# A change to a kernel

A Trainium2 kernel in raw Bass. Each change is traced through the code before it is run; then its result is given, and at the end why.

## The inputs

From the reference program:

~~~python
D_MODEL = 1024
BATCH = 1
SEQ = 512
DEPTH = 1
PLE_DIM = 256
D_CONV = 512
CONV_A_WIDTH = 3
N_HEADS = 4
HEAD_K = 128
HEAD_V = 128
D_DN_K = N_HEADS * HEAD_K
D_DN_V = N_HEADS * HEAD_V
CONV_DN_WIDTH = 3
CHUNK = 64
D_FF = 4 * D_MODEL
EPS = 1e-6
SPLITS = (D_CONV, D_CONV, D_CONV, 2 * D_DN_K + D_DN_V, D_DN_V,
          N_HEADS, N_HEADS, N_HEADS, N_HEADS, D_MODEL, D_MODEL)
D_IN_PROJ = sum(SPLITS)
kernel_name = "hybrid_gated_conv_deltanet_encoder_block"
_drawn_inputs = setup_inputs
def setup_inputs(seed: int = 0) -> dict:
    key = jax.random.key(seed)
    ks = jax.random.split(key, 24)
    L = DEPTH
    f32 = jnp.float32
    def dense(k, fan_in, fan_out):
        return jax.random.normal(k, (L, fan_in, fan_out), f32) * fan_in ** -0.5
    def gain(k, n):
        return 1.0 + 0.02 * jax.random.normal(k, (L, n), f32)
    a_log_f = jnp.log(jax.random.uniform(ks[5], (L, N_HEADS), f32, 1.0, 16.0))
    a_log_b = jnp.log(jax.random.uniform(ks[6], (L, N_HEADS), f32, 1.0, 16.0))
    def dt_bias(k):
        u = jax.random.uniform(k, (L, N_HEADS), f32)
        dt = jnp.exp(u * (jnp.log(0.1) - jnp.log(0.001)) + jnp.log(0.001))
        return dt + jnp.log(-jnp.expm1(-dt))
    return {
        "x": jax.random.normal(ks[0], (BATCH, SEQ, D_MODEL), f32),
        "p": jax.random.normal(ks[1], (DEPTH, BATCH, SEQ, PLE_DIM), f32),
        "g_mix": gain(ks[2], D_MODEL),
        "w_in": dense(ks[3], D_MODEL, D_IN_PROJ),
        "conv_a": jax.random.normal(ks[4], (L, CONV_A_WIDTH, D_CONV), f32) * CONV_A_WIDTH ** -0.5,
        "conv_qkv": jax.random.normal(ks[7], (L, CONV_DN_WIDTH, 2 * D_DN_K + D_DN_V), f32) * CONV_DN_WIDTH ** -0.5,
        "a_log_f": a_log_f,
        "a_log_b": a_log_b,
        "dt_bias_f": dt_bias(ks[8]),
        "dt_bias_b": dt_bias(ks[9]),
        "g_dn_norm": gain(ks[10], HEAD_V),
        "w_a_out": dense(ks[11], D_CONV, D_MODEL),
        "w_dn_out": dense(ks[12], D_DN_V, D_MODEL),
        "w_o": dense(ks[13], D_MODEL, D_MODEL),
        "g_ffn": gain(ks[14], D_MODEL),
        "w_ff1": dense(ks[15], D_MODEL, D_FF),
        "w_ff2": dense(ks[16], D_FF, D_MODEL),
        "g_ple": gain(ks[17], D_MODEL),
        "w_ple_gate": dense(ks[18], D_MODEL, D_MODEL),
        "w_ple_proj": dense(ks[19], PLE_DIM, D_MODEL),
        "g_final": 1.0 + 0.02 * jax.random.normal(ks[20], (D_MODEL,), f32),
    }
def setup_inputs(seed=0):
    import zlib
    import numpy as np
    out = dict(_drawn_inputs(seed))
    spreads = {}
    factors = {'g_mix': 2.929,
     'a_log_f': 24.317,
     'g_dn_norm': 35.199,
     'g_ffn': 13.674,
     'g_ple': 200.0,
     'g_final': 25.949,
     'dt_bias_f': 51.32,
     'w_ple_gate': 24.48,
     'p': 8.0,
     'w_ple_proj': 8.0}
    for name, (base, spread) in spreads.items():
        noise = np.random.default_rng([zlib.crc32(name.encode()), seed]).standard_normal(out[name].shape)
        drawn = base * np.exp(spread * noise) if base else spread * noise
        out[name] = __import__('jax').numpy.asarray(drawn.astype(out[name].dtype))
    for name, factor in factors.items():
        out[name] = (out[name] * factor).astype(out[name].dtype)
    return out
~~~

## The kernel

This version passes the check below. Parts that the changes do not touch are left out, as marked.

~~~python
from contextlib import ExitStack
import numpy as np
import concourse.bass as bass
from concourse import mybir
ALU = mybir.AluOpType
ACT = mybir.ActivationFunctionType
F32 = mybir.dt.float32
F32R = mybir.dt.float32r
BF16 = mybir.dt.bfloat16
P = 128
TOK = 512
D = 1024
KD = D // P
H = 4
NC = TOK // P
LEVELS = 7
D_FF = 4 * D
EPS = 1e-6
DIRS = 2
SLAB = 2048
UNITS = 16
S_PP = 0
S_K, S_Q, S_V = 1, 3, 5
S_BXC = 7
S_WA = 13
S_GA = 15
S_Z = 19
S_GD = 21
S_WD = 25
S_WO = 27
S_FF = 31
FF_GROUPS = 4
FF_SLABS = 8
S_PG = S_FF + FF_GROUPS * FF_SLABS
N_SLABS = S_PG + 4
RING = 2
HI_PARTS, LO_PARTS = 2, 4
SQ = 3
C_GMIX, C_GFFN, C_GPLE, C_GFIN = 0, 8, 16, 24
C_CONVA = 32
C_CONVQ = C_CONVA + 12
C_GDN = C_CONVQ + 36
C_ALOG = C_GDN + 1
C_DTB = C_ALOG + 8
C_PARITY = C_DTB + 8
C_PICK = C_PARITY + 2 * LEVELS
C_W16 = C_PICK + H * H
N_COLS = C_W16 + KD * 16
def tiles_of(s):
    if s in (S_WA, S_WA + 1, S_WD, S_WD + 1):
        return 4
    return 8 if s == S_PP else 2
def first_tile(s):
    return sum(tiles_of(r) for r in range(s))
ORDER = [c for n in range(NC // 2) for c in (n, NC - 1 - n)]
DELTA = {}
def _put(unit, *what):
    DELTA.setdefault(unit, []).append(what)
# ... lines 59 to 80 left out
                           (7, "write", 0), (9, "write", 1)):
        _put(_b + _at, _what, _n, _d)
def chunk_of(n, d):
    return n if d == 0 else NC - 1 - n
def pair(n, d):
    return DIRS * n + d + 1
def added(r, k):
    return sum(KD - 2 + (q in (1, 2)) for q in range(r)) + max(k, 1)
def level(i, l):
    return i * LEVELS + l + 1
def upper(i, l):
    return i * (LEVELS - 1) + l
def encoder_block(nc, x_t, p_t, stream, cols_in, masks_in, levels_in, out, ple_kept):
    with ExitStack() as ctx:
        def sb(name, shape, dt=F32):
            return ctx.enter_context(nc.sbuf_tensor(name, shape, dt))
        def sem(name):
            return ctx.enter_context(nc.semaphore(name))
        raw = sb("raw", [P, RING, SLAB])
        w_hi = sb("w_hi", [P, RING, SLAB], F32R)
        w_lo = sb("w_lo", [P, RING, SLAB], F32R)
        act_hi = sb("act_hi", [P, KD, TOK], F32R)
        act_lo = sb("act_lo", [P, KD, TOK], F32R)
        cols = sb("cols", [P, N_COLS])
# ... lines 105 to 117 left out
        norm_t = sb("norm_t", [P, 6, NC * H])
        KB = 256
        arena_stack = ExitStack()
        arena = arena_stack.enter_context(nc.sbuf_tensor("arena", [P, 118 * KB], F32))
        def carve(start_kb, *shape):
            flat = arena[:, start_kb * KB:start_kb * KB + int(np.prod(shape))]
            names = " ".join(f"a{i}" for i in range(len(shape)))
            sizes = {f"a{i}": shape[i] for i in range(1, len(shape))}
            return flat.rearrange(f"p ({names}) -> p {names}", **sizes) if len(shape) > 1 else flat
# ... lines 127 to 172 left out
        h_t = carve(64, KD, TOK)
        relu_t = carve(80, 2, TOK)
        hid_f = carve(84, 2, TOK)
        rb = carve(88, TOK)
        acc = carve(90, TOK)
        sq_t = carve(92, SQ, TOK)
        ple = carve(32, KD, TOK)
        sig_p = carve(48, 2, TOK)
# ... lines 181 to 190 left out
        ident, incl_f, incl_b, strict_f, strict_b, ones = (masks[:, i, :] for i in range(6))
# ... lines 192 to 195 left out
        dense = ctx.enter_context(nc.psum_tensor("dense", [P, 4, TOK], F32))
        extra = ctx.enter_context(nc.psum_tensor("extra", [P, 4, TOK], F32))
        cols_in_s, masks_in_s, levels_in_s = sem("cols_landed"), sem("masks_landed"), sem("levels_landed")
        x_in_s = [sem(f"x_landed{i}") for i in range(4)]
        x2_in_s, p_in_s, out_s = sem("x_again_landed"), sem("p_landed"), sem("out_stored")
        raw_s = [sem(f"raw_landed{i}") for i in range(RING)]
        hi_s, lo_s, tile_s = sem("w_hi_made"), sem("w_lo_made"), sem("tile_done")
        read_s = [sem(f"tile_read{i}") for i in range(4)]
        sq_s, acc_s, sqsum_s = sem("square_made"), sem("square_added"), sem("squares_summed")
        ms_s, root_s, col_s = sem("mean_made"), sem("root_made"), sem("rstd_made")
        rbps_s, rb_s = sem("rstd_spread"), sem("rstd_copied")
# ... lines 207 to 229 left out
        hp_s = sem("ple_added")
        hh_s, hf_s, hl_s = sem("hid_hi_made"), sem("hid_squared"), sem("hid_lo_made")
        ph_s, pl_s, gp_s = sem("p_hi_made"), sem("p_lo_made"), sem("ple_gate")
        spill_s, ple_in_s = sem("ple_stored"), sem("ple_landed")
        gain_s, fin_s, finp_s = sem("final_gain"), sem("final_made"), sem("final_made_by_pool")
# ... lines 235 to 237 left out
        assert FF_T0 % 4 == 0 and FF_SLABS % RING == 0
        def bank(u):
            return dense[:, u % 4, :]
        def split_view(t, s, nk=KD):
            return t[:, s % RING, :].rearrange("p (k n) -> p k n", k=nk)
        def conv_col(i, tap):
            at = C_CONVQ + tap * 3 * H + (i + H if i < H else i - H if i < 2 * H else i)
            return cols[:, at:at + 1]
        def over_heads(m):
            return m.unsqueeze(1).broadcast_to([P, H, P])
        def heads_of(flat):
            return flat.rearrange("p (h n) -> p h n", h=H)
        def part(t, slot, q, parts):
            return t[:, slot, q * SLAB // parts:(q + 1) * SLAB // parts]
        def scan_banks(n, d):
            return (0, 1) if n > 0 and d == 0 else (2, 3)
        def slot_of(n, d):
            return d if n > 0 else 0
        def wait_read(eng, u):
            eng.wait_ge(read_s[u % 4], u // 4 + 1)
        def tile_ends(s, j):
            nk = UNITS // tiles_of(s)
            return j // nk if j % nk == nk - 1 else None
        block = ctx.enter_context(nc.Block())
        @block.sync
        def _(sp):
            sp.dma_start(p_in, p_t).then_inc(p_in_s, 16)
            sp.dma_start(raw[:, 0, :], stream[0]).then_inc(raw_s[0], 16)
            for i in range(4):
                sp.dma_start(x_in[:, 2 * i:2 * i + 2, :], x_t[:, 2 * i:2 * i + 2, :]).then_inc(x_in_s[i], 16)
            sp.dma_start(masks[:], masks_in).then_inc(masks_in_s, 16)
            sp.dma_start(raw[:, 1, :], stream[1]).then_inc(raw_s[1], 16)
            sp.dma_start(cols[:], cols_in).then_inc(cols_in_s, 16)
            sp.dma_start(lmask[:], levels_in).then_inc(levels_in_s, 16)
            def slab_pair(i):
                for r in range(RING):
                    sp.wait_ge(lo_s, i * (RING * LO_PARTS) + LO_PARTS * (r + 1 - RING))
                    sp.dma_start(raw[:, r, :], stream[bass.ds(i * RING + r, 1)].rearrange("s p n -> p (s n)"))\
                      .then_inc(raw_s[r], 16)
            before_x = S_WD // RING + 1
            with sp.Fori(1, before_x) as i:
                slab_pair(i)
            sp.wait_ge(otr_s, H)
            sp.dma_start(h_t, x_t).then_inc(x2_in_s, 16)
            with sp.Fori(before_x, N_SLABS // RING) as i:
                slab_pair(i)
            for s in range(N_SLABS // RING * RING, N_SLABS):
                sp.wait_ge(lo_s, LO_PARTS * (s + 1 - RING))
                sp.dma_start(raw[:, s % RING, :], stream[s]).then_inc(raw_s[s % RING], 16)
            for done, count, at, n in ((fin_s, 2, 0, 2), (finp_s, 1, 5, 1), (fin_s, 4, 2, 2), (finp_s, 2, 6, 1),
                                       (fin_s, 5, 4, 1), (finp_s, 3, 7, 1)):
                sp.wait_ge(done, count)
                sp.dma_start(out[:, at:at + n, :], h_t[:, at:at + n, :]).then_inc(out_s, 16)
            sp.wait_ge(out_s, 16 * 6)
            sp.wait_ge(spill_s, 32)
        @block.tensor
        def _(pe):
            mm = nc.tensor.matmul
            def three(o, wh, wl, ah, al, first, last):
                mm(o, wh, ah, start=first, stop=False)
                mm(o, wh, al, start=False, stop=False)
                return mm(o, wl, ah, start=False, stop=last)
            def unit(s, j, src):
# ... lines 301 to 303 left out
                if j == 0:
                    pe.wait_ge(hi_s, HI_PARTS * (s + 1))
                    pe.wait_ge(lo_s, LO_PARTS * (s + 1))
                u = first_tile(s) + m
                if k == 0 and u >= 4:
                    pe.wait_ge(read_s[u % 4], u // 4)
                ah, al = src
                last = three(bank(u), wh[:, k, m * P:(m + 1) * P], wl[:, k, m * P:(m + 1) * P],
                             ah[:, k, :], al[:, k, :], k == 0, k == nk - 1)
                if k == nk - 1:
                    last.then_inc(tile_s, 1)
            def norm_total(r, a, sq):
                alone = r in (0, 3)
                pe.wait_ge(acc_s, added(r, KD - 1 - alone))
                for c in range(NC):
                    ins = mm(extra[:, c, 0:1], a[:, c * P:(c + 1) * P], ones[:, 0:1], start=True, stop=not alone)
                if alone:
                    pe.wait_ge(sq_s, (r + 1) * KD)
                    for c in range(NC):
                        ins = mm(extra[:, c, 0:1], sq[:, (KD - 1) % SQ, c * P:(c + 1) * P], ones[:, 0:1],
                                 start=False, stop=True)
                ins.then_inc(sqsum_s, 1)
            def norm_spread(r):
                pe.wait_ge(col_s, r + 1)
                for c in range(NC):
                    last = mm(extra[:, 0, c * P:(c + 1) * P], norm_t[:, 3, c:c + 1].broadcast_to([P, P]), ident,
                              start=True, stop=True)
                last.then_inc(rbps_s, 1)
            def small_projection():
                pe.wait_ge(w16h_s, 1)
                pe.wait_ge(w16l_s, 1)
                wh = w16_hi[:].rearrange("p (k n) -> p k n", k=KD)
                wl = w16_lo[:].rearrange("p (k n) -> p k n", k=KD)
                for k in range(KD):
                    last = three(extra[0:16, 1, :], wh[:, k, :], wl[:, k, :], act_hi[:, k, :], act_lo[:, k, :],
                                 k == 0, k == KD - 1)
                last.then_inc(ba_s, 1)
            def turn_projection():
                pe.wait_ge(bat_s, 1)
                for c in range(NC):
                    last = nc.tensor.transpose(extra[:, 1, 16 * c:16 * c + 16], ba_t[0:16, c * P:(c + 1) * P],
                                               ident[0:16, 0:16])
                last.then_inc(batr_s, 1)
            def gate_sums():
                pe.wait_ge(g_s, 1)
                for q, lhs in enumerate((incl, strict, (ones, ones))):
                    for d in range(DIRS):
                        at = (q * DIRS + d) * NC * H
                        last = mm(extra[:, 1, at:at + NC * H].rearrange("p (c h) -> p c h", c=NC),
                                  lhs[d], gate[:, :, d * H:(d + 1) * H], start=True, stop=True)
                last.then_inc(gsum_s, 1)
            def square_sums(h):
                if h == 0:
                    pe.wait_ge(kcopy_s, 4)
                pe.wait_ge(qsquare_s, h + 1)
                mm(extra[0:H, 3, :], cols[:, C_PICK + H * h:C_PICK + H * (h + 1)], sq_q[:, h % 2, :],
                   start=h == 0, stop=h == H - 1).then_inc(ss_s, 1)
            def turn_squares():
                pe.wait_ge(qrow_s, 1)
                for c in range(NC):
                    last = nc.tensor.transpose(extra[:, 3, c * H:(c + 1) * H], q_rows[0:H, c * P:(c + 1) * P],
                                               ident[0:H, 0:H])
                last.then_inc(qturn_s, 1)
# ... lines 367 to 380 left out
            def qkv_aux(i):
                h = i % H
                if i < H:
                    to_tokens(i, k_t, h)
                elif i < 2 * H:
                    square_sums(h)
                else:
                    to_tokens(i - H, v_t, h)
            def heads(o, lhs, rhs):
                for h in range(H):
                    last = mm(o[:, h * P:(h + 1) * P], lhs(h), rhs(h), start=True, stop=True)
                return last
            def decay_sums(i):
                pe.wait_ge(gm_s, i + 1)
                pe.wait_ge(gb_s, i + 1)
                if i == 0:
                    pe.wait_ge(nf_s, KD)
                else:
                    pe.wait_ge(vm_s, upper(i - 1, LEVELS - 1))
                mm(extra[:, 0, :], strict[0], gate_f.rearrange("p h n -> p (h n)"), start=True, stop=False)
                mm(extra[:, 0, :], strict[1], gate_b.rearrange("p h n -> p (h n)"), start=False, stop=True)\
                    .then_inc(dsum_s, 1)
# ... lines 403 to 416 left out
            def level_ax(i, l):
                pe.wait_ge(y_s, upper(i, l))
                if l == 1:
                    pe.wait_ge(p_s, i + 1)
                else:
                    pe.wait_ge(vm_s, upper(i, l - 1))
                heads(extra[:, 0, :], lambda h: a_t[:, h, :], lambda h: y[:, h, :]).then_inc(v_s, 1)
            def level_xax(i, l):
                pe.wait_ge(vm_s, upper(i, l))
                pe.wait_ge(z_s, upper(i, l))
                pe.wait_ge(xt_s, level(i, l - 1))
                heads(extra[:, 1, :], lambda h: z_t[:, h, :], lambda h: ax[:, h, :]).then_inc(xvx_s, 1)
            def turn(i, l):
                pe.wait_ge(xu_s, level(i, l))
                src = inv_t[:, ORDER[i]] if l == 0 else inv
                for h in range(H):
                    last = nc.tensor.transpose(extra[:, 1, h * P:(h + 1) * P], src[:, h, :], ident)
                last.then_inc(turn_s, 1)
            def scan_read(n, d):
                t = slice(chunk_of(n, d) * P, (chunk_of(n, d) + 1) * P)
                b_r, b_o = scan_banks(n, d)
                pe.wait_ge(st_s, pair(n - 1, d))
                pe.wait_ge(oadd_s, pair(n - 1, d))
                if (n, d) == (1, 0):
                    pe.wait_ge(xt_s, level(NC - 1, LEVELS - 1))
                heads(extra[:, b_r, :], lambda h: k_t[:, h, t], lambda h: state[:, d, h, :])
                heads(extra[:, b_o, :], lambda h: q_t[:, h, t], lambda h: state[:, d, h, :]).then_inc(sread_s, 1)
            def scan_solve(n, d):
                pe.wait_ge(trix_s, pair(n, d))
                if n > 0:
                    pe.wait_ge(r_s, pair(n - 1, d))
                elif d == 0:
                    pe.wait_ge(vcopy_s, 4)
                else:
                    pe.wait_ge(st_s, pair(0, 0))
                heads(extra[:, scan_banks(n, d)[0], :], lambda h: tri_x[slot_of(n, d)][:, h, :],
                      lambda h: r_buf[:, d, h, :] if n > 0 else v_tok[:, chunk_of(n, d), h, :]).then_inc(xr_s, 1)
# ... lines 454 to 467 left out
            def delta(what, *at):
                if what in ("decay", "kk", "qk", "ax", "xax", "turn", "read", "solve", "write"):
                    {"decay": decay_sums, "kk": lambda i: products(i, 0), "qk": lambda i: products(i, 1),
                     "ax": level_ax, "xax": level_xax, "turn": turn, "read": scan_read, "solve": scan_solve,
                     "write": scan_write}[what](*at)
# ... lines 473 to 516 left out
            def ff_group(i, first):
                for b in range(FF_SLABS):
                    pe.wait_ge(hi_s, i * (HI_PARTS * FF_SLABS) + HI_PARTS * (S_FF + b + 1))
                    pe.wait_ge(lo_s, i * (LO_PARTS * FF_SLABS) + LO_PARTS * (S_FF + b + 1))
                    wh, wl = split_view(w_hi, S_FF + b), split_view(w_lo, S_FF + b)
                    ah, al = f_src if b < FF_SLABS // 2 else hid_src
                    for m in range(2):
                        u = 2 * b + m
                        pe.wait_ge(read_s[u % 4], i * 4 + (FF_T0 + u) // 4)
                        for k in range(KD):
                            if first and u == 0:
                                pe.wait_ge(nhi_s, 2 * KD + k + 1)
                                pe.wait_ge(nlo_s, KD // 2 + KD + k + 1)
                            if u == FF_SLABS:
                                pe.wait_ge(hh_s, i * 8 + (k + 1))
                                pe.wait_ge(hl_s, i * 8 + (k + 1))
                            last = three(bank(u), wh[:, k, m * P:(m + 1) * P], wl[:, k, m * P:(m + 1) * P],
                                         ah[:, k, :], al[:, k, :], k == 0, k == KD - 1)
                        last.then_inc(tile_s, 1)
                        if first and u == 0:
                            norm_total(1, acc, sq_t)
                        if first and u == 1:
                            norm_spread(1)
            ff_group(0, True)
            with pe.Fori(1, FF_GROUPS) as i:
                ff_group(i, False)
            for s in range(S_PG, N_SLABS):
                for j in range(UNITS):
                    if s == S_PG and j < KD:
                        pe.wait_ge(nhi_s, 3 * KD + j + 1)
                        pe.wait_ge(nlo_s, KD // 2 + 2 * KD + j + 1)
                    unit(s, j, n_src)
                    if (s, j) == (S_PG, 7):
                        norm_total(2, acc, sq_t)
                    if (s, j) == (S_PG, 12):
                        norm_spread(2)
            norm_total(3, acc, sq_t)
            norm_spread(3)
        @block.scalar
        def _(act):
            A = nc.scalar.activation
            def split_hi(s, q):
                if q == 0:
                    act.wait_ge(raw_s[s % RING], 16 * (s // RING + 1))
                    if s >= RING:
                        act.wait_ge(tile_s, first_tile(s - RING + 1))
                A(part(w_hi, s % RING, q, HI_PARTS), part(raw, s % RING, q, HI_PARTS), ACT.Copy).then_inc(hi_s, 1)
            def square(r, k, sq, src):
                if k >= SQ:
                    act.wait_ge(acc_s, added(r, k - SQ))
                elif r > 1:
                    act.wait_ge(sqsum_s, r)
                A(sq[:, k % SQ, :], src, ACT.Square).then_inc(sq_s, 1)
            def norm_root(r):
                act.wait_ge(ms_s, r + 1)
                A(norm_t[:, 1, 0:NC], norm_t[:, 0, 0:NC], ACT.Sqrt).then_inc(root_s, 1)
            def norm_copy(r):
                act.wait_ge(rbps_s, r + 1)
                A(rb, extra[:, 0, :], ACT.Copy).then_inc(rb_s, 1)
            def qkv_tile(i):
                u = first_tile(S_K) + i
                act.wait_ge(tile_s, u + 1)
                A(conv_t[:, i % 2, :], bank(u), ACT.Copy, scale=conv_col(i, 1)).then_inc(tap_s, 1)
                wait_read(act, u)
                to = (k_t, q_t, v_t)[i // H][:, i % H, :]
                A(to, conv_t[:, i % 2, :], ACT.Silu).then_inc(silu_s, 1)
                if H <= i < 2 * H:
                    h = i - H
                    act.wait_ge(silu_s, i + 1)
                    if h > 1:
                        act.wait_ge(ss_s, h - 1)
                    A(sq_q[:, h % 2, :], to, ACT.Square).then_inc(qsquare_s, 1)
            def delta(what, i, l=0):
                if what == "gates" and l == 1:
# ... lines 591 to 679 left out
            def keep(k):
                act.wait_ge(tile_s, k + 1)
                A(ple_out[k // 4][:, k % 4, :], bank(k), ACT.Copy).then_inc(read_s[k % 4], 1)
                if k % 4 == 3:
                    for u in range(k - 3, k + 1):
                        wait_read(act, u)
                    act.dma_start(ple_kept[:, k - 3:k + 1, :], ple_out[k // 4]).then_inc(spill_s, 16)
# ... lines 687 to 745 left out
            def ff_group(i, first, last):
                for b in range(FF_SLABS):
                    r = (S_FF + b + 1) % RING
                    act.wait_ge(raw_s[r], i * (16 * FF_SLABS // RING) + 16 * ((S_FF + b + 1) // RING + 1))
                    act.wait_ge(tile_s, i * 16 + (FF_T0 + 2 * b))
                    for q in range(HI_PARTS):
                        A(part(w_hi, r, q, HI_PARTS), part(raw, r, q, HI_PARTS), ACT.Copy).then_inc(hi_s, 1)
                    if first and b == 0:
                        norm_root(1)
                        norm_copy(1)
                    if b < FF_SLABS // 2:
                        for m in range(2):
                            u = 2 * b + m
                            act.wait_ge(read_s[u % 4], i * 4 + ((FF_T0 + u) // 4 + 1))
                            if not first:
                                act.wait_ge(tile_s, i * 16 + FF_T0)
                            A(hid_hi[:, 2 * b + m, :], relu_t[:, m, :], ACT.Square).then_inc(hh_s, 1)
                            if not first or b > 0:
                                act.wait_ge(hl_s, i * 8 + (2 * b + m - 1))
                            A(hid_f[:, m, :], relu_t[:, m, :], ACT.Square).then_inc(hf_s, 1)
                    elif last:
                        for m in range(2):
                            u = 2 * b + m
                            k = u - 8
                            act.wait_ge(read_s[u % 4], i * 4 + ((FF_T0 + u) // 4 + 1))
                            A(act_hi[:, k, :], h_t[:, k, :], ACT.Copy, scale=cols[:, C_GPLE + k:C_GPLE + k + 1])\
                                .then_inc(nhi_s, 1)
                            square(2, k, sq_t, h_t[:, k, :])
# ... lines 774 to 776 left out
            ff_group(FF_GROUPS - 1, False, True)
            act.wait_ge(tile_s, first_tile(S_PG))
            act.wait_ge(spill_s, 32)
            act.dma_start(ple, ple_kept).then_inc(ple_in_s, 16)
            norm_root(2)
            for q in range(HI_PARTS):
                split_hi(S_PG + 1, q)
            norm_copy(2)
            for s in range(S_PG, N_SLABS):
                if S_PG < s < N_SLABS - 1:
                    for q in range(HI_PARTS):
                        split_hi(s + 1, q)
                for m in range(2):
                    i = 2 * (s - S_PG) + m
                    wait_read(act, first_tile(s) + m)
                    A(sig_p[:, m, :], sig_p[:, m, :], ACT.Sigmoid).then_inc(gp_s, 1)
                    act.wait_ge(hp_s, i + 1)
                    square(3, i, sq_t, h_t[:, i, :])
            norm_root(3)
            act.wait_ge(sq_s, 4 * KD)
            for k in range(5, KD):
                A(h_t[:, k, :], h_t[:, k, :], ACT.Copy, scale=cols[:, C_GFIN + k:C_GFIN + k + 1]).then_inc(gain_s, 1)
            norm_copy(3)
        @block.vector
        def _(dve):
            V = nc.vector
            steps = [0]
            def link(ins):
                steps[0] += 1
                ins.then_inc(dv_s, 1)
                dve.wait_ge(dv_s, steps[0])
            def split_lo(s, q):
                dve.wait_ge(hi_s, HI_PARTS * s + q * HI_PARTS // LO_PARTS + 1)
                V.tensor_tensor(part(w_lo, s % RING, q, LO_PARTS), part(raw, s % RING, q, LO_PARTS),
                                part(w_hi, s % RING, q, LO_PARTS).bitcast(F32), ALU.subtract).then_inc(lo_s, 1)
            def rsqrt_steps(x, root, t, to):
                link(V.reciprocal(root, root))
                link(V.tensor_tensor(t, root, root, ALU.mult))
                link(V.scalar_tensor_tensor(t, t, -0.5, x, ALU.mult, ALU.mult))
                return V.scalar_tensor_tensor(to, t, 1.5, root, ALU.add, ALU.mult)
            def norm_rstd(r):
                dve.wait_ge(sqsum_s, r + 1)
                V.tensor_scalar(norm_t[:, 0, 0:NC], extra[:, :, 0:1].rearrange("p c o -> p (c o)"), 1.0 / D, EPS,
                                ALU.mult, ALU.add).then_inc(ms_s, 1)
                dve.wait_ge(root_s, r + 1)
                x, root, t, to = (norm_t[:, i, 0:NC] for i in range(4))
                rsqrt_steps(x, root, t, to).then_inc(col_s, 1)
            def qkv_tile(i):
                u = first_tile(S_K) + i
                dve.wait_ge(tap_s, i + 1)
                c = conv_t[:, i % 2, :]
                link(V.scalar_tensor_tensor(c[:, 1:TOK], bank(u)[:, 0:TOK - 1], conv_col(i, 0), c[:, 1:TOK],
                                            ALU.mult, ALU.add))
                V.scalar_tensor_tensor(c[:, 0:TOK - 1], bank(u)[:, 1:TOK], conv_col(i, 2), c[:, 0:TOK - 1],
                                       ALU.mult, ALU.add).then_inc(read_s[u % 4], 1)
            def merged_lo(i):
                dve.wait_ge(nhi_s, KD + i + 1)
                V.tensor_tensor(act_lo[:, i, :], mg_f[:, i % 2, :], act_hi[:, i, :].bitcast(F32), ALU.subtract)\
                    .then_inc(nlo_s, 1)
            def finish_tile(s, m):
# ... lines 837 to 839 left out
                elif s < S_WA:
                    g, what = divmod(s - S_BXC, 3)
                    i = 2 * g + m
                    if what == 1:
                        dve.wait_ge(tile_s, u + 1)
                        wait_read(dve, first_tile(s - 1) + m)
                        V.tensor_tensor(bx[:, m, :], b_sb[:, m, :], bank(u), ALU.mult).then_inc(read_s[u % 4], 1)
                        wait_read(dve, u)
                        if g:
# ... lines 849 to 889 left out
            def spread(col):
                return col.unsqueeze(2).broadcast_to([P, col.shape[1], P])
            def norm_lo(k):
                dve.wait_ge(nhi_s, k + 1)
                V.tensor_tensor(act_lo[:, k, :], n_f[:, k % 4, :], act_hi[:, k, :].bitcast(F32), ALU.subtract)\
                    .then_inc(nlo_s, 1)
# ... lines 896 to 942 left out
            def blocks(i, l):
                for h in range(H):
                    c = ORDER[i] * H + h
                    last = V.scalar_tensor_tensor(y[:, h, :], inv[:, h, :], c_lvl[:, l, c:c + 1], tri[l],
                                                  ALU.mult, ALU.mult)
                last.then_inc(y_s, 1)
            def make_k(i):
                dve.wait_ge(kk_s, i + 1)
                dve.wait_ge(dexp_s, i + 1)
                link(V.tensor_tensor(a_t, heads_of(extra[:, 1, :]), decay, ALU.mult))
                for h in range(H):
                    c = ORDER[i] * H + h
                    last = V.scalar_tensor_tensor(y[:, h, :], a_t[:, h, :], c_lvl[:, 0, c:c + 1], off[0],
                                                  ALU.mult, ALU.mult)
                link(last)
                V.tensor_tensor(inv_t[:, ORDER[i]], over_heads(ident), y, ALU.subtract).then_inc(xu_s, 1)
            def make_p(i):
                dve.wait_ge(qk_s, i + 1)
                V.tensor_tensor(qk[:, ORDER[i]], heads_of(extra[:, 0, :]), decay, ALU.mult).then_inc(p_s, 1)
                if i == 0:
                    dve.wait_ge(ecol_s, 1)
                    link(V.tensor_scalar(neg_run[:], e_cols[:, 0], -1.0, None, ALU.mult))
                    for d in range(DIRS):
                        link(V.tensor_tensor(c1_end[:, :, d, :], c1[:, :, d, :], e_cols[:, 1, d], ALU.mult))
            def turned(i, l):
                if l == 0:
                    dve.wait_ge(xt_s, level(i, 0))
                    dve.wait_ge(xu_s, level(i, 0))
                    blocks(i, 1)
            def mask_ax(i, l):
                dve.wait_ge(v_s, upper(i, l))
                V.tensor_tensor(ax, heads_of(extra[:, 0, :]), over_heads(off[l]), ALU.mult).then_inc(vm_s, 1)
            def update_inverse(i, l):
                dve.wait_ge(xvx_s, upper(i, l))
                V.tensor_tensor(inv, inv, heads_of(extra[:, 1, :]), ALU.subtract).then_inc(xu_s, 1)
                if l < LEVELS - 1:
                    dve.wait_ge(xu_s, level(i, l))
                    blocks(i, l + 1)
# ... lines 981 to 1017 left out
            def delta(what, *at):
                if what in ("make_k", "make_p", "turn", "ax", "xax", "read", "write"):
                    {"make_k": make_k, "make_p": make_p, "turn": turned, "ax": mask_ax, "xax": update_inverse,
                     "read": scan_read, "write": scan_write}[what](*at)
            def output_norm():
                dve.wait_ge(ac_s, NC * H + 2)
                dve.wait_ge(qsq_s, 1)
                link(V.tensor_scalar(norm_t[:, 5, :], q_sq[:], EPS, EPS * P, ALU.add, ALU.mult))
                V.scalar_tensor_tensor(norm_t[:, 0, :], o_sq[:], 1.0 / P, norm_t[:, 5, :], ALU.mult, ALU.add)\
                    .then_inc(omean_s, 1)
                dve.wait_ge(oroot_s, 1)
                x, root, t, to = (norm_t[:, i, :] for i in range(4))
                link(rsqrt_steps(x, root, t, to))
                flat = o_acc.rearrange("p c h n -> p (c h) n")
                V.tensor_tensor(flat, flat, spread(norm_t[:, 3, :]), ALU.mult).then_inc(onorm_s, 1)
# ... lines 1033 to 1104 left out
            def ff_group(i, first, last):
                for b in range(FF_SLABS):
                    r = (S_FF + b + 1) % RING
                    for q in range(LO_PARTS):
                        dve.wait_ge(hi_s, i * (HI_PARTS * FF_SLABS)
                                    + (HI_PARTS * (S_FF + b + 1) + q * HI_PARTS // LO_PARTS + 1))
                        V.tensor_tensor(part(w_lo, r, q, LO_PARTS), part(raw, r, q, LO_PARTS),
                                        part(w_hi, r, q, LO_PARTS).bitcast(F32), ALU.subtract).then_inc(lo_s, 1)
                    if first and b == 0:
                        norm_rstd(1)
                        dve.wait_ge(rb_s, 1)
                    for m in range(2):
                        u = 2 * b + m
                        dve.wait_ge(tile_s, i * 16 + (FF_T0 + u + 1))
                        if b < FF_SLABS // 2:
                            if not first or b > 0:
                                dve.wait_ge(hf_s, i * 8 + (u - 1))
                            V.scalar_tensor_tensor(relu_t[:, m, :], bank(u), 0.0, rb, ALU.max, ALU.mult)\
                                .then_inc(read_s[u % 4], 1)
                            dve.wait_ge(hf_s, i * 8 + (u + 1))
                            V.tensor_tensor(hid_lo[:, u, :], hid_f[:, m, :], hid_hi[:, u, :].bitcast(F32), ALU.subtract)\
                                .then_inc(hl_s, 1)
                        else:
                            k = u - 8
                            V.tensor_tensor(h_t[:, k, :], h_t[:, k, :], bank(u), ALU.add).then_inc(read_s[u % 4], 1)
                            if last:
                                dve.wait_ge(nhi_s, 3 * KD + k + 1)
                                V.scalar_tensor_tensor(act_lo[:, k, :], h_t[:, k, :],
                                                       cols[:, C_GPLE + k:C_GPLE + k + 1],
                                                       act_hi[:, k, :].bitcast(F32), ALU.mult, ALU.subtract)\
                                    .then_inc(nlo_s, 1)
# ... lines 1136 to 1138 left out
            ff_group(FF_GROUPS - 1, False, True)
            norm_rstd(2)
            for q in range(LO_PARTS):
                split_lo(S_PG + 1, q)
            dve.wait_ge(rb_s, 2)
            dve.wait_ge(ple_in_s, 16)
            for s in range(S_PG, N_SLABS):
                if S_PG < s < N_SLABS - 1:
                    for q in range(LO_PARTS):
                        split_lo(s + 1, q)
                for m in range(2):
                    i = 2 * (s - S_PG) + m
                    u = first_tile(s) + m
                    dve.wait_ge(tile_s, u + 1)
                    V.tensor_tensor(sig_p[:, m, :], bank(u), rb, ALU.mult).then_inc(read_s[u % 4], 1)
                    dve.wait_ge(gp_s, i + 1)
                    link(V.tensor_tensor(sig_p[:, m, :], sig_p[:, m, :], ple[:, i, :], ALU.mult))
                    V.tensor_tensor(h_t[:, i, :], h_t[:, i, :], sig_p[:, m, :], ALU.add).then_inc(hp_s, 1)
            norm_rstd(3)
            dve.wait_ge(rb_s, 3)
            for k in range(5):
                V.scalar_tensor_tensor(h_t[:, k, :], h_t[:, k, :], cols[:, C_GFIN + k:C_GFIN + k + 1], rb,
                                       ALU.mult, ALU.mult).then_inc(fin_s, 1)
        @block.gpsimd
        def _(pool):
            G = nc.gpsimd
            def delta(what, i, l=0):
                if what == "gates" and l == 0:
                    if i == 0:
                        pool.wait_ge(g_s, 1)
                    else:
                        pool.wait_ge(dsum_s, i)
                    for h in range(H):
                        last = G.tensor_scalar(gate_f[:, h, :], incl[0], gate[:, ORDER[i], h:h + 1], None, ALU.mult)
                    last.then_inc(gm_s, 1)
                if what == "turn" and l < LEVELS - 1:
                    if l == 0:
                        pool.wait_ge(xu_s, level(i, 0))
                        pool.wait_ge(p_s, i + 1)
                    else:
                        pool.wait_ge(xt_s, level(i, l))
                    G.tensor_tensor(z_t, inv_t[:, ORDER[i]], over_heads(tri[l + 1]), ALU.mult).then_inc(z_s, 1)
                if what == "tri":
                    n, d = i, l
                    slot, sign = slot_of(n, d), 1 - 2 * d
                    keep = dict(compare_op=ALU.is_ge, fill=0.0, base=0, pattern=[[0, H], [sign, P]],
                                channel_multiplier=-sign)
                    pool.wait_ge(xt_s, level(ORDER.index(chunk_of(n, d)), LEVELS - 1))
                    if (n, d) == (1, 1):
                        pool.wait_ge(xt_s, level(NC - 1, LEVELS - 1))
                    elif n > 1 or d == 1 or n == 1:
                        before = pair(0, 0) if n == 0 else pair(0, 1) if n == 1 else pair(n - 1, d)
                        pool.wait_ge(xr_s, before)
                        pool.wait_ge(in_s, before)
                    G.affine_select(out=tri_x[slot], in_=inv_t[:, chunk_of(n, d)], **keep).then_inc(trix_s, 1)
                    G.affine_select(out=tri_qk[slot], in_=qk[:, chunk_of(n, d)], **keep).then_inc(triqk_s, 1)
            for k in range(1, KD, 2):
                pool.wait_ge(nhi_s, k + 1)
                G.tensor_tensor(act_lo[:, k, :], n_f[:, k % 4, :], act_hi[:, k, :].bitcast(F32), ALU.subtract)\
                    .then_inc(nlp_s, 1)
            for at in sorted(DELTA):
                for step in DELTA[at]:
                    delta(*step)
            for i in range(KD):
                wait_read(pool, first_tile(S_WD) + i)
                pool.wait_ge(sigau_s, i + 1)
                G.tensor_tensor(mg_f[:, i % 2, :], mg_f[:, i % 2, :], mixed[:, i, :], ALU.add).then_inc(mg_s, 1)
            for r in range(1, 4):
                for k in range(1, KD - (r == 3)):
                    pool.wait_ge(sq_s, r * KD + k + 1)
                    if k > 1:
                        pool.wait_ge(acc_s, added(r, k - 1))
                    elif r > 1:
                        pool.wait_ge(sqsum_s, r)
                    G.tensor_tensor(acc, sq_t[:, 0, :] if k == 1 else acc, sq_t[:, k % SQ, :], ALU.add)\
                        .then_inc(acc_s, 1)
            pool.wait_ge(rb_s, 3)
            for k in range(5, KD):
                pool.wait_ge(gain_s, k - 4)
                G.tensor_tensor(h_t[:, k, :], h_t[:, k, :], rb, ALU.mult).then_inc(finp_s, 1)
def _slabs(w, nk, width):
    rows, n = w.shape
    return w.reshape(nk, P, n // width, width).transpose(2, 1, 0, 3).reshape(n // width, P, nk * width)
def _features(a):
    return np.ascontiguousarray(a.T.reshape(-1, P, TOK).transpose(1, 0, 2))
def _masks():
    i = np.arange(P)
    row, col = i[:, None], i[None, :]
    m = np.stack([row == col, row <= col, row >= col, row > col, row < col, row >= 0 * col], axis=1)
    same = [row >> l == col >> l for l in range(LEVELS + 1)]
    levels = [same[l + 1] & ~same[l] for l in range(LEVELS)]
    for l in range(1, LEVELS):
        levels.append(same[l] & np.where(row >> l & 1, row <= col, row >= col))
    return m.astype(np.float32), np.stack(levels, axis=1)
def kernel(**inputs):
# ... lines 1234 to 1240 left out
    gd_at = ga_at + D
    def part(at, n):
        return _slabs(w_in[:, at:at + n], KD, 256)
    bxc = [part(at + 256 * g, 256) for g in range(2) for at in (b_at, x_at, c_at)]
# ... lines 1245 to 1254 left out
    cols = np.zeros((P, N_COLS), np.float32)
    def put(at, m):
        cols[:, at:at + m.shape[1]] = m
# ... lines 1258 to 1264 left out
    for at, f, b in ((C_ALOG, "a_log_f", "a_log_b"), (C_DTB, "dt_bias_f", "dt_bias_b")):
# ... lines 1266 to 1269 left out
    put(C_PICK, np.broadcast_to(np.eye(H, dtype=np.float32).reshape(1, H * H), (P, H * H)))
# ... lines 1271 to 1275 left out
    args = [nc.dram_tensor(n, v.shape, mybir.dt.from_np(v.dtype), kind="ExternalInput").ap()
            for n, v in arrays.items()]
    args.append(nc.dram_tensor("out_t", (P, KD, TOK), F32, kind="ExternalOutput").ap())
    args.append(nc.dram_tensor("ple_kept", (P, KD, TOK), F32, kind="Internal").ap())
# ... lines 1280 to 1283 left out
~~~

## The check

Each version is built for the chip and then run in the instruction-level simulator with its race detector on. The run must end, and the outputs must be finite and agree with the reference within bounds. A version can fail by a data race, a semaphore race, a deadlock, NaN or inf, wrong values, a read of memory that it has not written, or a refusal by the build. The simulator fills memory that was never written with NaN and refuses most reads of bytes that still belong to an earlier tile.

## Change 1, to the kernel above

~~~diff
--- before.py
+++ after.py
@@ -84,6 +84,12 @@
     return n if d == 0 else NC - 1 - n
 def pair(n, d):
     return DIRS * n + d + 1
+HALF = TOK // 2
+T_LAST = first_tile(N_SLABS - 1)
+def chunks_of(r):
+    return range(NC) if r < 3 else range(NC // 2 * (r - 3), NC // 2 * (r - 2))
+def tokens_of(r):
+    return slice(chunks_of(r)[0] * P, (chunks_of(r)[-1] + 1) * P)
 def added(r, k):
     return sum(KD - 2 + (q in (1, 2)) for q in range(r)) + max(k, 1)
 def level(i, l):
@@ -258,6 +264,8 @@
         def tile_ends(s, j):
             nk = UNITS // tiles_of(s)
             return j // nk if j % nk == nk - 1 else None
+        def spread_bank(r):
+            return 2 if r == 4 else 0
         block = ctx.enter_context(nc.Block())
         @block.sync
         def _(sp):
@@ -284,11 +292,12 @@
             for s in range(N_SLABS // RING * RING, N_SLABS):
                 sp.wait_ge(lo_s, LO_PARTS * (s + 1 - RING))
                 sp.dma_start(raw[:, s % RING, :], stream[s]).then_inc(raw_s[s % RING], 16)
-            for done, count, at, n in ((fin_s, 2, 0, 2), (finp_s, 1, 5, 1), (fin_s, 4, 2, 2), (finp_s, 2, 6, 1),
-                                       (fin_s, 5, 4, 1), (finp_s, 3, 7, 1)):
-                sp.wait_ge(done, count)
-                sp.dma_start(out[:, at:at + n, :], h_t[:, at:at + n, :]).then_inc(out_s, 16)
-            sp.wait_ge(out_s, 16 * 6)
+            for half in range(2):
+                t = slice(half * HALF, (half + 1) * HALF)
+                for done, count, at, n in ((fin_s, 3, 0, 3), (finp_s, 1, 5, 1), (fin_s, 5, 3, 2), (finp_s, 3, 6, 2)):
+                    sp.wait_ge(done, half * (5 if done is fin_s else 3) + count)
+                    sp.dma_start(out[:, at:at + n, t], h_t[:, at:at + n, t]).then_inc(out_s, 16)
+            sp.wait_ge(out_s, 16 * 8)
             sp.wait_ge(spill_s, 32)
         @block.tensor
         def _(pe):
@@ -313,20 +322,21 @@
                 if k == nk - 1:
                     last.then_inc(tile_s, 1)
             def norm_total(r, a, sq):
-                alone = r in (0, 3)
-                pe.wait_ge(acc_s, added(r, KD - 1 - alone))
-                for c in range(NC):
+                alone = [] if r in (1, 2) else [KD - 1] if r == 0 else [KD - 2, KD - 1]
+                pe.wait_ge(acc_s, added(min(r, 3), KD - 1 - len(alone)))
+                for c in chunks_of(r):
                     ins = mm(extra[:, c, 0:1], a[:, c * P:(c + 1) * P], ones[:, 0:1], start=True, stop=not alone)
                 if alone:
-                    pe.wait_ge(sq_s, (r + 1) * KD)
-                    for c in range(NC):
-                        ins = mm(extra[:, c, 0:1], sq[:, (KD - 1) % SQ, c * P:(c + 1) * P], ones[:, 0:1],
-                                 start=False, stop=True)
+                    pe.wait_ge(sq_s, (r + 1) * KD if r == 0 else 4 * KD + 2 * (r - 3))
+                for k in alone:
+                    for c in chunks_of(r):
+                        ins = mm(extra[:, c, 0:1], sq[:, k % SQ, c * P:(c + 1) * P], ones[:, 0:1],
+                                 start=False, stop=k == alone[-1])
                 ins.then_inc(sqsum_s, 1)
             def norm_spread(r):
                 pe.wait_ge(col_s, r + 1)
-                for c in range(NC):
-                    last = mm(extra[:, 0, c * P:(c + 1) * P], norm_t[:, 3, c:c + 1].broadcast_to([P, P]), ident,
+                for c in chunks_of(r):
+                    last = mm(extra[:, spread_bank(r), c * P:(c + 1) * P], norm_t[:, 3, c:c + 1].broadcast_to([P, P]), ident,
                               start=True, stop=True)
                 last.then_inc(rbps_s, 1)
             def small_projection():
@@ -540,7 +550,7 @@
             ff_group(0, True)
             with pe.Fori(1, FF_GROUPS) as i:
                 ff_group(i, False)
-            for s in range(S_PG, N_SLABS):
+            for s in range(S_PG, N_SLABS - 1):
                 for j in range(UNITS):
                     if s == S_PG and j < KD:
                         pe.wait_ge(nhi_s, 3 * KD + j + 1)
@@ -550,8 +560,25 @@
                         norm_total(2, acc, sq_t)
                     if (s, j) == (S_PG, 12):
                         norm_spread(2)
-            norm_total(3, acc, sq_t)
-            norm_spread(3)
+            for q in range(4):
+                half, m = divmod(q, 2)
+                u = T_LAST + q
+                t = slice(half * HALF, (half + 1) * HALF)
+                if q == 0:
+                    pe.wait_ge(hi_s, HI_PARTS * N_SLABS)
+                    pe.wait_ge(lo_s, LO_PARTS * N_SLABS)
+                pe.wait_ge(read_s[u % 4], u // 4)
+                for k in range(KD):
+                    wh, wl = split_view(w_hi, N_SLABS - 1), split_view(w_lo, N_SLABS - 1)
+                    last = three(bank(u)[:, 0:HALF], wh[:, k, m * P:(m + 1) * P], wl[:, k, m * P:(m + 1) * P],
+                                 act_hi[:, k, t], act_lo[:, k, t], k == 0, k == KD - 1)
+                    if (q, k) == (3, KD - 2):
+                        norm_spread(3)
+                last.then_inc(tile_s, 1)
+                if q == 2:
+                    norm_total(3, acc, sq_t)
+            norm_total(4, acc, sq_t)
+            norm_spread(4)
         @block.scalar
         def _(act):
             A = nc.scalar.activation
@@ -569,10 +596,11 @@
                 A(sq[:, k % SQ, :], src, ACT.Square).then_inc(sq_s, 1)
             def norm_root(r):
                 act.wait_ge(ms_s, r + 1)
-                A(norm_t[:, 1, 0:NC], norm_t[:, 0, 0:NC], ACT.Sqrt).then_inc(root_s, 1)
+                at = slice(chunks_of(r)[0], chunks_of(r)[-1] + 1)
+                A(norm_t[:, 1, at], norm_t[:, 0, at], ACT.Sqrt).then_inc(root_s, 1)
             def norm_copy(r):
                 act.wait_ge(rbps_s, r + 1)
-                A(rb, extra[:, 0, :], ACT.Copy).then_inc(rb_s, 1)
+                A(rb[:, tokens_of(r)], extra[:, spread_bank(r), tokens_of(r)], ACT.Copy).then_inc(rb_s, 1)
             def qkv_tile(i):
                 u = first_tile(S_K) + i
                 act.wait_ge(tile_s, u + 1)
@@ -782,8 +810,8 @@
             for q in range(HI_PARTS):
                 split_hi(S_PG + 1, q)
             norm_copy(2)
-            for s in range(S_PG, N_SLABS):
-                if S_PG < s < N_SLABS - 1:
+            for s in range(S_PG, N_SLABS - 1):
+                if S_PG < s:
                     for q in range(HI_PARTS):
                         split_hi(s + 1, q)
                 for m in range(2):
@@ -792,11 +820,28 @@
                     A(sig_p[:, m, :], sig_p[:, m, :], ACT.Sigmoid).then_inc(gp_s, 1)
                     act.wait_ge(hp_s, i + 1)
                     square(3, i, sq_t, h_t[:, i, :])
-            norm_root(3)
-            act.wait_ge(sq_s, 4 * KD)
-            for k in range(5, KD):
-                A(h_t[:, k, :], h_t[:, k, :], ACT.Copy, scale=cols[:, C_GFIN + k:C_GFIN + k + 1]).then_inc(gain_s, 1)
+            def gain(k, t):
+                A(h_t[:, k, t], h_t[:, k, t], ACT.Copy, scale=cols[:, C_GFIN + k:C_GFIN + k + 1]).then_inc(gain_s, 1)
+            act.wait_ge(sq_s, 4 * KD - 2)
+            gain(5, slice(0, TOK))
+            for q in range(4):
+                half, m = divmod(q, 2)
+                t = slice(half * HALF, (half + 1) * HALF)
+                wait_read(act, T_LAST + q)
+                A(sig_p[:, m, t], sig_p[:, m, t], ACT.Sigmoid).then_inc(gp_s, 1)
+                act.wait_ge(hp_s, KD - 2 + q + 1)
+                A(sq_t[:, (KD - 2 + m) % SQ, t], h_t[:, KD - 2 + m, t], ACT.Square).then_inc(sq_s, 1)
+                if q == 1:
+                    norm_root(3)
+                    act.wait_ge(sq_s, 4 * KD)
+                    gain(6, t)
+                    gain(7, t)
             norm_copy(3)
+            norm_root(4)
+            act.wait_ge(sq_s, 4 * KD + 2)
+            gain(6, t)
+            gain(7, t)
+            norm_copy(4)
         @block.vector
         def _(dve):
             V = nc.vector
@@ -816,10 +861,11 @@
                 return V.scalar_tensor_tensor(to, t, 1.5, root, ALU.add, ALU.mult)
             def norm_rstd(r):
                 dve.wait_ge(sqsum_s, r + 1)
-                V.tensor_scalar(norm_t[:, 0, 0:NC], extra[:, :, 0:1].rearrange("p c o -> p (c o)"), 1.0 / D, EPS,
+                at = slice(chunks_of(r)[0], chunks_of(r)[-1] + 1)
+                x, root, t, to = (norm_t[:, i, at] for i in range(4))
+                V.tensor_scalar(x, extra[:, at, 0:1].rearrange("p c o -> p (c o)"), 1.0 / D, EPS,
                                 ALU.mult, ALU.add).then_inc(ms_s, 1)
                 dve.wait_ge(root_s, r + 1)
-                x, root, t, to = (norm_t[:, i, 0:NC] for i in range(4))
                 rsqrt_steps(x, root, t, to).then_inc(col_s, 1)
             def qkv_tile(i):
                 u = first_tile(S_K) + i
@@ -1142,8 +1188,8 @@
                 split_lo(S_PG + 1, q)
             dve.wait_ge(rb_s, 2)
             dve.wait_ge(ple_in_s, 16)
-            for s in range(S_PG, N_SLABS):
-                if S_PG < s < N_SLABS - 1:
+            for s in range(S_PG, N_SLABS - 1):
+                if S_PG < s:
                     for q in range(LO_PARTS):
                         split_lo(s + 1, q)
                 for m in range(2):
@@ -1154,11 +1200,26 @@
                     dve.wait_ge(gp_s, i + 1)
                     link(V.tensor_tensor(sig_p[:, m, :], sig_p[:, m, :], ple[:, i, :], ALU.mult))
                     V.tensor_tensor(h_t[:, i, :], h_t[:, i, :], sig_p[:, m, :], ALU.add).then_inc(hp_s, 1)
-            norm_rstd(3)
-            dve.wait_ge(rb_s, 3)
-            for k in range(5):
-                V.scalar_tensor_tensor(h_t[:, k, :], h_t[:, k, :], cols[:, C_GFIN + k:C_GFIN + k + 1], rb,
-                                       ALU.mult, ALU.mult).then_inc(fin_s, 1)
+            def finish(half):
+                t = slice(half * HALF, (half + 1) * HALF)
+                dve.wait_ge(rb_s, 3 + half)
+                for k in range(5):
+                    V.scalar_tensor_tensor(h_t[:, k, t], h_t[:, k, t], cols[:, C_GFIN + k:C_GFIN + k + 1], rb[:, t],
+                                           ALU.mult, ALU.mult).then_inc(fin_s, 1)
+            for q in range(4):
+                half, m = divmod(q, 2)
+                u, k = T_LAST + q, KD - 2 + m
+                t = slice(half * HALF, (half + 1) * HALF)
+                dve.wait_ge(tile_s, u + 1)
+                V.tensor_tensor(sig_p[:, m, t], bank(u)[:, 0:HALF], rb[:, t], ALU.mult).then_inc(read_s[u % 4], 1)
+                dve.wait_ge(gp_s, KD - 2 + q + 1)
+                link(V.tensor_tensor(sig_p[:, m, t], sig_p[:, m, t], ple[:, k, t], ALU.mult))
+                V.tensor_tensor(h_t[:, k, t], h_t[:, k, t], sig_p[:, m, t], ALU.add).then_inc(hp_s, 1)
+                if q == 2:
+                    norm_rstd(3)
+            finish(0)
+            norm_rstd(4)
+            finish(1)
         @block.gpsimd
         def _(pool):
             G = nc.gpsimd
@@ -1204,7 +1265,7 @@
                 pool.wait_ge(sigau_s, i + 1)
                 G.tensor_tensor(mg_f[:, i % 2, :], mg_f[:, i % 2, :], mixed[:, i, :], ALU.add).then_inc(mg_s, 1)
             for r in range(1, 4):
-                for k in range(1, KD - (r == 3)):
+                for k in range(1, KD - 2 * (r == 3)):
                     pool.wait_ge(sq_s, r * KD + k + 1)
                     if k > 1:
                         pool.wait_ge(acc_s, added(r, k - 1))
@@ -1212,10 +1273,12 @@
                         pool.wait_ge(sqsum_s, r)
                     G.tensor_tensor(acc, sq_t[:, 0, :] if k == 1 else acc, sq_t[:, k % SQ, :], ALU.add)\
                         .then_inc(acc_s, 1)
-            pool.wait_ge(rb_s, 3)
-            for k in range(5, KD):
-                pool.wait_ge(gain_s, k - 4)
-                G.tensor_tensor(h_t[:, k, :], h_t[:, k, :], rb, ALU.mult).then_inc(finp_s, 1)
+            for half in range(2):
+                pool.wait_ge(rb_s, 3 + half)
+                for k in range(5, KD):
+                    pool.wait_ge(gain_s, max(k - 4 + 2 * half, 1) if k > 5 else 1)
+                    t = slice(half * HALF, (half + 1) * HALF)
+                    G.tensor_tensor(h_t[:, k, t], h_t[:, k, t], rb[:, t], ALU.mult).then_inc(finp_s, 1)
 def _slabs(w, nk, width):
     rows, n = w.shape
     return w.reshape(nk, P, n // width, width).transpose(2, 1, 0, 3).reshape(n // width, P, nk * width)
~~~

### Trace

1. The hunks in order.
   - Helpers `HALF`, `T_LAST`, `chunks_of`, `tokens_of`, `spread_bank`: round 3 covers chunks 0 and 1, round 4 covers chunks 2 and 3. Round 4 spreads into `extra` bank 2.
   - Sync: output stores by half, on `fin_s`, `finp_s`, `out_s`.
   - PE: `norm_total` and `norm_spread` work by chunk. The last slab becomes four half-width tiles q = 0..3 in `dense`, on `tile_s` and `read_s`.
   - ACT: `norm_root` and `norm_copy` are sliced. The tail has a sigmoid and a square per q, and gains, on `gp_s`, `hp_s`, `sq_s`, `ms_s`, `root_s`, `gain_s`.
   - DVE: `norm_rstd` is sliced, with a tail loop over q, then `finish(0)`, `norm_rstd(4)`, `finish(1)`.
   - Pool: round 3 adds stop at k = 5, and the final products run by half.

2. Tile numbers. `S_PG` = 31 + 32 = 63 and `N_SLABS` = 67. Tile counts are 8 for slab 0, 4 for each of four slabs, and 2 for the others. So `T_LAST` = 8 + 4·4 + 61·2 = 146. The four tiles are u = 146, 147, 148, 149, in banks 2, 3, 0, 1. The PE wait `u // 4` gives 36, 36, 37, 37. Bank 2 held tiles 2 to 142 before, which is 36 reads, and bank 0 held tiles 0 to 144, which is 37. The counts agree with `wait_read`, which asks u // 4 + 1. A half tile of 256 columns stays inside one bank.

3. `extra` banks. Round 3 writes column 0 of banks 0 and 1, round 4 column 0 of banks 2 and 3. Spread 3 takes bank 0 columns 0 to 255, after `col_s` = 4. Spread 4 takes bank 2 columns 256 to 511, after `col_s` = 5, so after DVE has read column 0. `norm_copy(3)` reads bank 0 while round 4 uses banks 2 and 3. No shared bank is open. In `norm_total(3)` each chunk has its own bank, so `start=True` for chunk 1 does not clear the bits of chunk 0. The Trainium skill gives the cleared region as one 2 KiB bank on the written quadrants, so this grouping holds.

4. Does the round 3 accumulation count agree? Pool adds k = 1..5. The PE waits `added(3, 5)`, five above the base. `alone` is [6, 7]. The squares counted on `sq_s` before the tail are 3·8 + 6 = 30 = `4 * KD - 2`; q = 0..3 bring 31, 32, 33, 34. Round 3 asks 32 and round 4 asks 34. The counts fit.

5. Are the slots of `sq_t` free when the tail squares write? Slots are k % 3, so k = 6 uses slot 0 and k = 7 slot 1. Slot 0 held k = 3. Before, `square(3, 6)` would have done `act.wait_ge(acc_s, added(r, k - SQ))`, that is three adds. The tail instead does only `act.wait_ge(hp_s, KD - 2 + q + 1)` and then `A(sq_t[:, (KD - 2 + m) % SQ, t], ...)`. ACT's last `acc_s` wait is in `square(3, 5)`, for `added(3, 2)`, which covers adds 1 and 2. Add 3 on Pool reads slot 0.

6. Does another engine carry the missing order? `hp_s` and `read_s` come from DVE, whose tail waits only on `tile_s`, `gp_s` and its own links. In its tail PE first waits on `acc_s` in `norm_total(3)`, after q = 2 has issued its `tile_s`. So the q = 0, 1 and 2 squares have no printed order against Pool adds 3 and 4. In time, Pool would normally be far ahead, as a PE tile separates the squares. This is an unordered write after read that stays open.

7. The round 3 handshake between ACT and DVE. In ACT's tail loop:
   - q = 0: `wait_read`, sigmoid, `gp_s` = 7, wait `hp_s` ≥ 7, square.
   - q = 1: sigmoid, `gp_s` = 8, wait `hp_s` ≥ 8, square, `sq_s` = 32; then `if q == 1: norm_root(3)`.
   - `norm_root(3)` does `act.wait_ge(ms_s, r + 1)`, so it waits for `ms_s` ≥ 4.

   Who raises `ms_s`? Only `norm_rstd`, whose calls for rounds 0, 1 and 2 give 3. The fourth is in DVE's tail: `if q == 2: norm_rstd(3)`, at the end of trip q = 2.

8. Can DVE finish trip q = 2 while ACT stands in `norm_root(3)`? At q = 2 DVE waits for tile 148 (`tile_s` ≥ 149), which PE delivers since bank 0 is free and `norm_total(3)` is issued after that tile. DVE multiplies into `sig_p[:, 0, 256:512]` and raises `read_s[0]`. Then it runs `dve.wait_ge(gp_s, KD - 2 + q + 1)` with 6 + 3 = 9. `gp_s` is 6 from the first three slabs plus 2, that is 8. The ninth increment is ACT's sigmoid at q = 2, which comes after `norm_root(3)` in ACT's program. ACT needs `ms_s` = 4 and DVE needs `gp_s` = 9. Each is later than the other's wait.

9. Could another source break the cycle? `output_norm` raises `omean_s`, not `ms_s`. `gp_s` is raised by the sigmoids alone, among the printed lines. The left-out ACT and DVE ranges lie before the tail or inside helpers of earlier phases, and in the passing version the counts of rounds 0 to 2 must be exact for their `r + 1` waits. The old code called `norm_root(3)` after all sigmoids, so no such cycle stood there. PE then also stops, in q = 3, at `norm_spread(3)`'s `col_s` ≥ 4. Pool stops at `rb_s` ≥ 3, and sync at `fin_s` ≥ 3.

10. Remaining places. `gain_s`: gain 5 gives 1, the first half 2 and 3, the second 4 and 5. Pool asks 1, 2, 3, then 1, 4, 5. They match. `fin_s` reaches 5 then 10, `finp_s` 3 then 6, and sync asks 3, 1, 5, 3, then 8, 4, 10, 6. Eight stores make 128. `rb` is overwritten by half: copy 3 on columns 0 to 255 after DVE's q = 0 and 1, copy 4 after q = 3. All operands of Pool are in SBUF, so its PSUM ban is not touched. The sliced `norm_t` and `extra[:, at, 0:1]` have matching width 2, or 4 for rounds 0 to 2.

11. Weighing. Two faults stand. The `sq_t` overwrite from step 6 lacks an order, but its conflict needs Pool to lag by whole tiles to do harm; a strict detector might name it before the stop. The cycle of step 8 does not depend on timing: on every schedule ACT waits at q = 1 for a signal that DVE can only send after ACT's q = 2. The forecast is that the run does not end, with a race on `sq_t` as the alternative.

Verdict before the run: it deadlocks (chance of passing: 2 in 100).

### Result

The version failed with a data race.

~~~text
RaceCondition: Single-core race (core 0)
WRITE(arena) without proper synchronization with prior op READ(arena) which is Pool instruction #90, but this WRITE is only synchronized with Pool instructions through #89.
Prior Instruction I-6764 :  PL TensorTensor wait:S[square_added]>=22 out=[dt.float32@arena_set+23040:[[30208, 128], [1, 512]]] in=[dt.float32@arena_set+23040:[[30208, 128], [1, 512]], dt.float32@arena_set+23552:[[30208, 128], [1, 512]]] op=AluOpType.add  update:S[square_added]++1
Current Instruction I-4920 : ACT Activation wait:S[ple_added]>=7 out=[dt.float32@arena_set+23552:[[30208, 128], [1, 256]]] in=[dt.float32@arena_set+19456:[[30208, 128], [1, 256]], 0, 1, 0] func=ActivationFunctionType.Square  update:S[square_made]++1
~~~

## Trying a fix

Step 5 found it: ACT's q = 0 square (`ple_added` >= 7, offset 23552) overwrites slot 0 while Pool's add 3 (#90, `square_added` >= 22) may read it. Slot 1 needs add 4 likewise. Step 8's cycle, which this stop hid, is mended with it.

~~~diff
--- before.py
+++ after.py
@@ -831,10 +831,12 @@
                 A(sig_p[:, m, t], sig_p[:, m, t], ACT.Sigmoid).then_inc(gp_s, 1)
                 act.wait_ge(hp_s, KD - 2 + q + 1)
+                act.wait_ge(acc_s, added(3, KD - 2 + m - SQ))
                 A(sq_t[:, (KD - 2 + m) % SQ, t], h_t[:, KD - 2 + m, t], ACT.Square).then_inc(sq_s, 1)
                 if q == 1:
-                    norm_root(3)
                     act.wait_ge(sq_s, 4 * KD)
                     gain(6, t)
                     gain(7, t)
+                if q == 2:
+                    norm_root(3)
             norm_copy(3)
             norm_root(4)
~~~

The squares now wait for `acc_s` 23 and 24, raised by Pool adds 3 and 4, which need only squares already made. `norm_root(3)` now follows the ninth `gp_s`, so DVE can reach `norm_rstd(3)`, while both first-half gains stay at q = 1 with their slice. PE gets `sq_s` 32 before that root. All counts stay the same. The risk left is a further unordered half-width access in the tail. Chance of passing: 87 in 100.

The patched version passed the check.

The run confirms that the version with both hunks passes. It tested neither alone, and no run showed the cycle that the cause calls hidden. It was not run on a chip. The patch cures the race: the first-half squares wait for Pool's reads of their slots. For q = 2 and 3 the same waits are already met. It moves ACT's round 3 root behind the third square; where the change had put it, before the third sigmoid, it could never run. No further place to mend shows.

## Why change 1 failed

Engines are ordered only by semaphores, as the Trainium skill's overview has it, so a slot that another engine reads may be rewritten only after a wait that covers that engine's last read. Before the change `square(3, 6)` had that wait on `acc_s`, and slot 1 was covered by the one in `square(3, 7)`. The tail loop writes its squares directly and lost both.

On a chip the write could corrupt the add if Pool lags. How often it would is not run.

The trace in hindsight. Steps 5 and 6 found the race, but step 11 ranked it badly: it "needs Pool to lag by whole tiles to do harm". The detector judges semaphore order, not elapsed time, as "only synchronized with Pool instructions through #89" shows. The q = 0 square is also issued before ACT reaches `norm_root(3)` at q = 1, so by the printed order the race is met first.

Step 6 was also wrong to include q = 2. ACT's `norm_root(3)` precedes that square in the failing version, and its `ms_s` ≥ 4 follows `sqsum_s`, which follows PE's `acc_s` wait. Only q = 0 (add 3) and q = 1 (add 4) are open. Its clause that DVE's tail waits only on `tile_s`, `gp_s` and its own links is false as well: `norm_rstd` there waits on `sqsum_s` and `root_s`, and `finish` on `rb_s`.

The cycle of steps 7 to 9 recounts correctly: ACT needs `ms_s` = 4 while DVE needs `gp_s` = 9. The failing run stopped before it could show, so no run confirms it.

To carry over. When a helper call is replaced by its bare instruction, list every wait inside the helper and check that the order each one gave is still made before the new write, by that wait or by another that covers it. An unordered write that is issued before a deadlock point ranks ahead of that deadlock under a race detector, if the access it conflicts with is issued before the run stops too.
